# A change to a kernel

A Trainium2 kernel in raw Bass for eight cores. Each change is traced through the code before it is run; then its result is given, and at the end why.

## The inputs

From the reference program:

~~~python
D_MODEL = 1024
BATCH = 8
SEQ = 2048
DEPTH = 2
DEC_BATCH = 128
DEC_SEQ = 4
PAST_LEN = 16384
PAGE_SIZE = 128
EXPAND = 2
E_A = EXPAND * D_MODEL
HEAD_K = 128
N_HEADS_A = E_A // HEAD_K
HEAD_V = E_A // N_HEADS_A
CHUNK_A = 64
E_B = EXPAND * D_MODEL
CHUNK_B = 128
GROUP_B = 128
N_GROUPS_B = E_B // GROUP_B
N_A_LAYERS = (DEPTH + 1) // 2
N_B_LAYERS = DEPTH // 2
ALPHA = (2 * DEPTH) ** 0.25
BETA = (8 * DEPTH) ** -0.25
LN_EPS = 1e-5
kernel_name = "hgrn2_chunk_gmlp_hybrid_step"
def setup_inputs(seed: int = 0) -> dict:
    key = jax.random.key(seed)
    ks = jax.random.split(key, 16)
    nrm = jax.random.normal
    f32 = jnp.float32
    return {
        "x_prompt": nrm(ks[0], (BATCH, SEQ, D_MODEL), f32),
        "x_sample": nrm(ks[1], (DEC_BATCH, DEC_SEQ, D_MODEL), f32),
        "state_hgrn": 0.5 * nrm(ks[2], (N_A_LAYERS, DEC_BATCH, N_HEADS_A, HEAD_K, HEAD_V), f32),
        "w_in_a": nrm(ks[3], (N_A_LAYERS, D_MODEL, 4 * E_A), f32) * D_MODEL ** -0.5,
        "lb_logits_a": 0.1 * nrm(ks[4], (N_A_LAYERS + 1, N_HEADS_A * HEAD_K), f32),
        "gnorm_a": 1.0 + 0.02 * nrm(ks[5], (N_A_LAYERS, E_A), f32),
        "w_out_a": nrm(ks[6], (N_A_LAYERS, E_A, D_MODEL), f32) * (E_A ** -0.5 * BETA),
        "w_in_b": nrm(ks[7], (N_B_LAYERS, D_MODEL, 3 * E_B), f32) * D_MODEL ** -0.5,
        "lnv_g_b": 1.0 + 0.02 * nrm(ks[8], (N_B_LAYERS, E_B), f32),
        "lnv_b_b": 0.02 * nrm(ks[9], (N_B_LAYERS, E_B), f32),
        "w_s_b": nrm(ks[10], (N_B_LAYERS, N_GROUPS_B, CHUNK_B, CHUNK_B), f32) * CHUNK_B ** -0.5,
        "b_s_b": 1.0 + 0.02 * nrm(ks[11], (N_B_LAYERS, N_GROUPS_B, CHUNK_B), f32),
        "w_out_b": nrm(ks[12], (N_B_LAYERS, E_B, D_MODEL), f32) * (E_B ** -0.5 * BETA),
        "ln_g": 1.0 + 0.02 * nrm(ks[13], (DEPTH, D_MODEL), f32),
        "ln_b": 0.02 * nrm(ks[14], (DEPTH, D_MODEL), f32),
    }
~~~

## The kernel

This version passes the check below. Parts that the changes do not touch are left out, as marked.

~~~python
import math
from contextlib import ExitStack
import numpy as np
import concourse.bass as bass
import concourse.mybir as mybir
from concourse.bass_utils import run_bass_kernel_spmd
F32 = mybir.dt.float32
BF16 = mybir.dt.bfloat16
AF = mybir.ActivationFunctionType
ALU = mybir.AluOpType
NCORES = 8
D = 1024
SEQ = 2048
NS = 16
NSTOK = 64
H = 16
ALPHA = 4.0 ** 0.25
EPS = 1e-5
SETS = {"tanh": ("silu", "gelu", "exp"), "silu": ("silu",), "gelu": ("gelu",), "ln": ("nle",), "exp": ("nle", "exp")}
ENGINES = ("pe", "act", "dve", "pool", "sp")
class Buf:
    def __init__(self, name, ap, space=None, lo=0, hi=0):
# ... lines 23 to 37 left out
    def __getitem__(self, k):
        return self.ap[k]
class Bank:
    def __init__(self, ps, front):
        self.ps = ps
        self.front = front
        self.lw = None
        self.rd = []
        self.peers = [self]
        self.bank = None
        self.left = 0
        self.ops = []
    def v(self, n=512, p=128, j=0, p0=0):
        return self.ps[p0:p0 + p, self.bank * 512 + j:self.bank * 512 + j + n]
class Op:
# ... lines 53 to 58 left out
        self.dma = dma
# ... lines 60 to 64 left out
        self.port = False
# ... lines 66 to 70 left out
class Plan:
    EPOCH = 3000
    RESERVE = 3
    SLACK = 0.25
    LAT = 0.05
    TABLE = 1.28
    DMALAT = 2.0
    DMABW = 200.0e3
    def __init__(self, nc, es):
        self.nc = nc
        self.es = es
        self.ops = []
        self.nsem = 0
        self.eng = {"pe": nc.tensor, "act": nc.scalar, "dve": nc.vector, "pool": nc.gpsimd, "sp": nc.sync}
        self.order = []
    def newsem(self, tag):
        self.nsem += 1
        return self.es.enter_context(self.nc.semaphore("s%s%d" % (tag, self.nsem)))
    def rec(self, e, fns, reads, writes, cost, fset=None, dma=False, port=False):
        op = Op(len(self.ops), e, fns, cost, fset, dma)
        op.port = port or (e == "pool" and not dma)
# ... lines 92 to 119 left out
        return op
    def dma(self, q, out, in_, sbuf, load, nbytes, is_out=False, early=0, after=None):
        op = self.rec(q, [lambda eng: eng.dma_start(out=out, in_=in_)], () if load else (sbuf,),
                      (sbuf,) if load else (), 0.6 if q == "pool" else 0.15, None, True)
        op.nbytes = nbytes
        op.sbuf = sbuf
        op.is_out = is_out
        op.prio -= early
        if after is not None:
            op.deps.add(after)
        if sbuf.lastdma is not None:
            op.deps.add(sbuf.lastdma)
        sbuf.lastdma = op.i
        return op
# ... lines 134 to 213 left out
    def emit(self):
# ... lines 215 to 269 left out
        for sval, sem in fin.values():
            self.eng["sp"].wait_ge(sem, sval)
def c_act(n):
    return 0.17 + 0.00084 * n
def c_dve(n):
    return 0.14 + 0.00107 * n
def c_pool(n):
    return 0.1 + 0.0023 * n
def c_mm(n):
    return max(0.045, 0.004 + n * 0.00045)
def MM(out, lhsT, rhs, start, stop):
    return lambda t: t.matmul(out(), lhsT=lhsT, rhs=rhs, start=start, stop=stop, skip_group_check=True)
def build_nc():
    nc = bass.Bass("TRN2", target_bir_lowering=False)
    def din(name, shape):
        return nc.dram_tensor(name, list(shape), F32, kind="ExternalInput").ap()
    def dout(name, shape):
        return nc.dram_tensor(name, list(shape), F32, kind="ExternalOutput").ap()
# ... lines 288 to 293 left out
    wv = din("wv", [128, 8 * 2048])
# ... lines 295 to 297 left out
    bs = din("bs", [1, 16 * 128])
    bss = din("bss", [1, 16 * 64])
# ... lines 300 to 303 left out
    lvbc = din("lvbc", [1, 2048])
# ... lines 305 to 311 left out
    with ExitStack() as es:
        S = Plan(nc, es)
        def raw(name, shape, dt):
            return es.enter_context(nc.sbuf_tensor(name, list(shape), dt))
        def sb(name, shape, dt):
            return Buf(name, raw(name, shape, dt))
        def P(fn, reads, writes, cost):
            return S.op("pool", fn, reads, writes, cost)
        def V(fn, reads, writes, cost, port=False):
            return S.rec("dve", [fn], reads, writes, cost, port=port)
        def A(fn, reads, writes, cost, fset=None):
            return S.op("act", fn, reads, writes, cost, fset)
        def T(fns, reads, writes, cost):
            return S.rec("pe", fns, reads, writes, cost)
        S.op = lambda e, fn, reads, writes, cost, fset=None: S.rec(e, [fn], reads, writes, cost, fset)
        PS = es.enter_context(nc.psum_tensor("PS", [128, 4096], F32))
        def bank(front=False):
            return Bank(PS, front)
        xt_raw = raw("XT", [128, 8, 1024], BF16)
        XT = [Buf("XT%d" % i, xt_raw[:, :, i * 128:(i + 1) * 128]) for i in range(8)]
        XTS = sb("XTS", [128, 8, 64], BF16)
        ot_raw = raw("OT", [128, 16, 1024], BF16)
        OT = [[Buf("OT%d_%d" % (g, i), None) for i in range(8)] for g in range(16)]
        ots_raw = raw("OTS", [128, 16, 64], BF16)
        OTS = [Buf("OTS%d" % g, None) for g in range(16)]
        wh_raw = raw("WH", [128, 4, 2048], BF16)
        WH = [Buf("WH%d" % k, wh_raw[:, k, :]) for k in range(4)]
        wb_raw = raw("WBIG", [128, 8, 2048], BF16)
        WBIG = [Buf("WB%d" % k, wb_raw[:, k, :]) for k in range(8)]
        sc_raw = raw("SC", [128, 16, 128], F32)
        SC = [Buf("SC%d" % h, sc_raw[:, h, :]) for h in range(H)]
        identF = sb("identF", [128, 128], F32)
        identB = sb("identB", [128, 128], BF16)
        onesB = sb("onesB", [128, 128], BF16)
        maskU = sb("maskU", [128, 128], F32)
        maskS = sb("maskS", [64, 64], F32)
        rowsel = sb("rowsel", [64, 16], BF16)
        scm = sb("scm", [128, 65], F32)
        rmS = sb("rmS", [128, 64], F32)
        lbc = sb("lbc", [128, 5 * 16 + 8], F32)
        gnc = sb("gnc", [128, 16], F32)
        WST = sb("WST", [128, 16 * 128], BF16)
        WSM = sb("WSM", [64, 16 * 64], BF16)
        LNG = sb("LNG", [128, 1024], F32)
        LNB = sb("LNB", [128, 1024], F32)
        GB = sb("GB", [128, 2048], BF16)
        RR = sb("RR", [128, 1024], BF16)
        RRS = sb("RRS", [128, 512], BF16)
        LL = sb("LL", [128, 1024], BF16)
        SCO = [sb("SCO%d" % i, [128, 4, 128], BF16) for i in range(2)]
        ARN = 18720
        arena = raw("ARENA", [128, ARN], F32)
        space = []
        class Carver:
            def __init__(self, off=0):
                self.off = off
            def get(self, name, shape, dt):
                n = int(np.prod(shape[1:]))
                words = n if dt is F32 else (n + 1) // 2
                lo = self.off
                self.off += words
                assert self.off <= ARN, (name, self.off)
                ap = arena[:, lo:lo + words]
                if dt is BF16:
                    ap = ap.bitcast(BF16)
                if len(shape) == 3:
                    ap = ap.rearrange("p (a b) -> p a b", b=shape[2])
                return Buf(name, ap, space, lo, lo + words)
        c0v = Carver(0)
        S0 = [[c0v.get("S0_%d%d" % (k, hf), [128, 1024], F32) for hf in range(2)] for k in range(2)]
        F = {}
        def f32(nm, k):
            F[nm, k] = c0v.get("%s%d" % (nm, k), [128, 512], F32)
        def b16(nm, k):
            F[nm, k] = c0v.get("%s%d" % (nm, k), [128, 512], BF16)
# ... lines 387 to 389 left out
        VM = c0v.get("VM", [128, 2048], BF16)
# ... lines 391 to 402 left out
        for k in range(2):
# ... lines 404 to 406 left out
            b16("Tb", k)
            F["Pst", k] = c0v.get("Pst%d" % k, [128, 5, 128], F32)
        for k in range(3):
            F["gin", k] = c0v.get("gin%d" % k, [128, 8], F32)
            F["G", k] = c0v.get("G%d" % k, [128, 8], F32)
        SF = {}
        for k in range(1):
            for nm in ("tg", "lf", "C", "rs"):
                SF[nm, k] = c0v.get("s%s%d" % (nm, k), [128, 64], F32)
            for nm in ("A", "B", "Sc", "osq"):
                SF[nm, k] = c0v.get("s%s%d" % (nm, k), [128, 64], BF16)
            for nm in ("V", "Ke"):
                SF[nm, k] = c0v.get("s%s%d" % (nm, k), [128, 128], BF16)
            SF["G", k] = c0v.get("sG%d" % k, [128, 16], F32)
        c1v = Carver(0)
        VG = [c1v.get("VG%d" % k, [128, 2048], F32) for k in range(2)]
        off = c1v.off
        NG = [c1v.get("NG%d" % k, [128, 2048], BF16) for k in range(2)]
        XIN = [c1v.get("XIN%d" % k, [128, 1024], F32) for k in range(2)]
        X1 = [c1v.get("X1_%d" % k, [128, 1024], F32) for k in range(9)]
        STT = [c1v.get("st%d" % k, [128, 40], F32) for k in range(4)]
        c2v = Carver(off)
        TT = [[c2v.get("T%d_%d" % (k, j), [128, 512], F32) for j in range(2)] for k in range(4)]
        c3v = Carver(off + 2048)
        GBF = [[c3v.get("gb%d_%d" % (k, j), [128, 512], F32) for j in range(2)] for k in range(2)]
        XST = [S0[0][0], S0[0][1], S0[1][0], S0[1][1]]
        P(lambda g: g.memset(identF[:], 0.0), (), (identF,), 0.3)
        P(lambda g: g.affine_select(out=identF[:], in_=identF[:], pattern=[[-1, 128]], compare_op=ALU.not_equal,
                                    fill=1.0, base=0, channel_multiplier=1), (identF,), (identF,), 0.5)
        P(lambda g: g.tensor_copy(out=identB[:], in_=identF[:]), (identF,), (identB,), 0.3)
        P(lambda g: g.memset(onesB[:], 1.0), (), (onesB,), 0.3)
        P(lambda g: g.memset(maskU[:], 1.0), (), (maskU,), 0.3)
        P(lambda g: g.affine_select(out=maskU[:], in_=maskU[:], pattern=[[1, 128]], compare_op=ALU.is_ge,
                                    fill=0.0, base=0, channel_multiplier=-1), (maskU,), (maskU,), 0.5)
        P(lambda g: g.memset(maskS[:], 1.0), (), (maskS,), 0.3)
        mS3 = maskS[:].rearrange("p (a b) -> p a b", b=4)
        P(lambda g: g.affine_select(out=mS3, in_=mS3, pattern=[[4, 16], [1, 4]], compare_op=ALU.is_ge,
                                    fill=0.0, base=0, channel_multiplier=-1), (maskS,), (maskS,), 0.5)
        P(lambda g: g.affine_select(out=mS3, in_=mS3, pattern=[[-4, 16], [0, 4]], compare_op=ALU.is_ge,
                                    fill=0.0, base=0, channel_multiplier=1), (maskS,), (maskS,), 0.5)
        P(lambda g: g.memset(rowsel[:], 1.0), (), (rowsel,), 0.3)
        P(lambda g: g.affine_select(out=rowsel[:], in_=rowsel[:], pattern=[[-4, 16]], compare_op=ALU.is_ge,
# ... lines 449 to 459 left out
        S.dma("sp", gnc[:], gnm[:, :], gnc, True, 8192)
        V(lambda v: v.tensor_tensor(out=lbc[:, 32:48], in0=lbc[:, 0:16], in1=lbc[:, 16:32], op=ALU.subtract), (lbc,), (lbc,), 0.2)
        A(lambda a: a.activation(out=lbc[:, 32:48], in_=lbc[:, 32:48], func=AF.Tanh, scale=0.5), (lbc,), (lbc,), 0.2, "tanh")
        V(lambda v: v.tensor_scalar(out=lbc[:, 0:16], in0=lbc[:, 32:48], scalar1=0.25, scalar2=0.75, op0=ALU.mult, op1=ALU.add), (lbc,), (lbc,), 0.2)
        V(lambda v: v.tensor_scalar(out=lbc[:, 16:32], in0=lbc[:, 32:48], scalar1=-0.25, scalar2=0.25, op0=ALU.mult, op1=ALU.add), (lbc,), (lbc,), 0.2)
        V(lambda v: v.tensor_scalar(out=lbc[:, 48:64], in0=lbc[:, 32:48], scalar1=0.25, scalar2=-0.25, op0=ALU.mult, op1=ALU.add), (lbc,), (lbc,), 0.2)
        V(lambda v: v.memset(lbc[:, 80:81], EPS), (lbc,), (lbc,), 0.1)
        A(lambda a: a.activation(out=lbc[:, 64:80], in_=lbc[:, 16:32], func=AF.Ln), (lbc,), (lbc,), 0.2, "ln")
        epsc = lbc[:, 80:81]
        def lnload(l):
            S.dma("sp", LNG[:], lng[l, 0, :].partition_broadcast(128), LNG, True, 524288)
            S.dma("sp", LNB[:], lnb[l, 0, :].partition_broadcast(128), LNB, True, 524288)
        def x_tile(j, row0, stg):
            rows = 128 if j < 8 else 64
            src = xp[row0:row0 + rows, :] if j < 8 else xs[0:rows, :]
            S.dma("sp", stg[0:rows, 0:1024], src, stg, True, rows * 4096, early=400)
            transposes(j, stg, 0)
        def transposes(j, stg, which):
            rows = 128 if j < 8 else 64
            for half in range(2):
                b = bank(True)
                T([lambda t, kc=half * 4 + q, q=q, b=b: t.transpose(b.v(rows, 128, q * 128), stg[0:rows, kc * 128:(kc + 1) * 128],
                                                                   identF[0:rows, 0:rows]) for q in range(4)],
                  (stg, identF), (b,), 0.48)
                xb = XT[j] if j < 8 else XTS
                dst = xb[:, half * 4:half * 4 + 4, :]
                if half == 0:
                    A(lambda a, b=b, dst=dst: a.activation(out=dst, in_=b.v().rearrange("p (a b) -> p a b", b=128)[:, :, 0:rows], func=AF.Copy),
                      (b,), (xb,), c_act(rows * 4))
                else:
                    V(lambda v, b=b, dst=dst: v.tensor_copy(out=dst, in_=b.v().rearrange("p (a b) -> p a b", b=128)[:, :, 0:rows]),
                      (b,), (xb,), c_dve(rows * 4))
        def wia_load(h):
            for hf in range(2):
                w = WH[(h % 2) * 2 + hf]
                S.dma("pool", w[:].rearrange("p (a b) -> p a b", b=512), wia[h, :, hf * 2048:(hf + 1) * 2048].rearrange("p (a b) -> p a b", b=512),
                      w, True, 1 << 20, early=300)
        def wuz_load(g):
            w = WH[g % 4]
            S.dma("pool", w[:].rearrange("p (a b) -> p a b", b=512), wuz[g].rearrange("p (a b) -> p a b", b=512), w, True, 1 << 20, early=200)
        def wbig_load(src, k, early=0, after=None):
            w = WBIG[k]
            S.dma("pool", w[:].rearrange("p (a b) -> p a b", b=512), src[:, k * 2048:(k + 1) * 2048].rearrange("p (a b) -> p a b", b=512),
                  w, True, 1 << 20, early=early, after=after)
        def l0_front(h, N, xt, xbufs, f, samp):
            Wk = [WH[(h % 2) * 2], WH[(h % 2) * 2 + 1]]
            W3 = wh_raw[:, (h % 2) * 2:(h % 2) * 2 + 2, :].rearrange("p a (k c) -> p (a k) c", c=512)
            c0 = lbc[:, h:h + 1]
            nc1 = lbc[:, 48 + h:49 + h]
            def proj(sl):
                b = bank(True)
                T([MM(lambda b=b: b.v(N), W3[:, kc, sl * 128:(sl + 1) * 128], xt[:, kc, :], kc == 0, kc == 7) for kc in range(8)],
                  (*Wk, *xbufs), (b,), 8 * c_mm(N))
                return b
            tg, lf = f["tg"], f["lf"]
            tz = proj(1)
            A(lambda a: a.activation(out=tz.v(N), in_=tz.v(N), func=AF.Tanh, scale=-0.5), (tz,), (tz,), c_act(N), "tanh")
            tq = proj(0)
            A(lambda a: a.activation(out=tq.v(N), in_=tq.v(N), func=AF.Silu), (tq,), (tq,), c_act(N), "silu")
            b = proj(3)
            A(lambda a, b=b: a.activation(out=tg[:, 0:N], in_=b.v(N), func=AF.Silu), (b,), (tg,), c_act(N), "silu")
            A(lambda a: a.activation(out=lf[:, 0:N], in_=tz.v(N), func=AF.Ln, scale=nc1, bias=c0), (tz, lbc), (lf,), c_act(N) + 0.2, "ln")
            ntile = 1 if samp else 4
            rows = 64 if samp else 128
            b = bank(True)
            T([MM(lambda b=b, ti=ti: b.v(128, rows, ti * 128), xt[:, kc, ti * 128:ti * 128 + rows], W3[:, kc, 256:384],
                  ti == 0 and kc == 0, kc == 7) for ti in range(ntile) for kc in range(8)],
              (*Wk, *xbufs), (b,), ntile * 8 * c_mm(128))
            Vt = f["V"]
            V(lambda v, b=b: v.tensor_copy(out=Vt[0:rows, 0:ntile * 128], in_=b.v(ntile * 128, rows)), (b,), (Vt,), c_dve(ntile * 128))
            return tz, tq
        def l0_prompt(u, sbi, h, bi):
            N = 512
# ... lines 533 to 599 left out
        def l0_out(h, N, f, bo, otb, ot):
            osq, rs, tg = f["osq"], f["rs"], f["tg"]
            A(lambda a: a.activation(out=osq[:, 0:N], in_=bo.v(N), func=AF.Square), (bo,), (osq,), c_act(N))
            b = bank()
            T([MM(lambda: b.v(N), onesB[:], osq[:, 0:N], True, True)], (onesB, osq), (b,), c_mm(N))
            A(lambda a: a.activation(out=rs[:, 0:N], in_=b.v(N), func=AF.Ln, scale=1.0 / 128.0, bias=epsc), (b, lbc), (rs,), c_act(N), "ln")
            A(lambda a: a.activation(out=rs[:, 0:N], in_=rs[:, 0:N], func=AF.Exp, scale=-0.5), (rs,), (rs,), c_act(N), "exp")
            V(lambda v: v.scalar_tensor_tensor(out=rs[:, 0:N], in0=bo.v(N), scalar=gnc[:, h:h + 1], in1=rs[:, 0:N], op0=ALU.mult, op1=ALU.mult),
              (bo, gnc, rs), (rs,), c_dve(N))
            P(lambda e: e.tensor_tensor(out=ot, in0=rs[:, 0:N], in1=tg[:, 0:N], op=ALU.mult), (rs, tg), otb, c_pool(N))
        def l0_sample(h):
            N = 64
# ... lines 612 to 637 left out
            for hf in range(2):
                X = S0[k][hf]
# ... lines 640 to 643 left out
            for hf in range(2):
                X = S0[k][hf]
# ... lines 646 to 651 left out
                P(lambda e, hf=hf, X=X: e.tensor_tensor(out=X[:].rearrange("p (i v) -> p i v", v=128), in0=X[:].rearrange("p (i v) -> p i v", v=128),
                                                        in1=G[:, hf * 8:hf * 8 + 8].rearrange("p (i o) -> p i o", o=1).to_broadcast([128, 8, 128]),
                                                        op=ALU.mult), (X, G), (X,), 1.9)
                S.dma("sp", sso[h, :, hf * 1024:(hf + 1) * 1024], X[:], X, False, 1 << 19, is_out=True)
            l0_out(h, N, f, bo, (OTS[h],), ots_raw[:, h, :])
        def tile_info(ti):
            if ti < 8:
                return 128, ti * 128
            return 64, 0
        def ot_src(ti, e):
            if ti < 8:
                return ot_raw[:, e, ti * 128:(ti + 1) * 128], OT[e][ti]
            return ots_raw[:, e, :], OTS[e]
        cnt = [0]
        def ln_stats(ti, pieces, src, rows, st):
            for c, ap in enumerate(pieces):
                V(lambda v, c=c, ap=ap: v.bn_stats(out=st[0:rows, c * 6:(c + 1) * 6], in_=ap), (src,), (st,), 0.69)
            n = len(pieces)
            V(lambda v: v.bn_aggr(out=st[0:rows, 24:26], in_=st[0:rows, 0:n * 6]), (st,), (st,), 0.23)
            A(lambda a: a.activation(out=st[0:rows, 26:27], in_=st[0:rows, 25:26], func=AF.Ln, scale=1.0, bias=epsc[0:rows, :]), (st, lbc), (st,), 0.25, "ln")
            A(lambda a: a.activation(out=st[0:rows, 26:27], in_=st[0:rows, 26:27], func=AF.Exp, scale=-0.5), (st,), (st,), 0.22, "exp")
        def outproj_ln(ti, resid, dst):
            rows, _ = tile_info(ti)
            st = STT[cnt[0] % 4]
            cnt[0] += 1
            srcs = [ot_src(ti, e) for e in range(16)]
            for nh in range(2):
                b = bank(True)
                T([MM(lambda b=b: b.v(512, rows), srcs[e][0], wb_raw[:, e // 2, (e % 2) * 1024 + nh * 512:(e % 2) * 1024 + nh * 512 + 512],
                      e == 0, e == 15) for e in range(16)], (*[s[1] for s in srcs], *WBIG), (b,), 16 * c_mm(512))
                V(lambda v, b=b, nh=nh: v.scalar_tensor_tensor(out=dst[0:rows, nh * 512:(nh + 1) * 512], in0=resid[0:rows, nh * 512:(nh + 1) * 512],
                                                               scalar=ALPHA, in1=b.v(512, rows), op0=ALU.mult, op1=ALU.add),
                  (resid, b), (dst,), c_dve(512))
            ln_stats(ti, [dst[0:rows, nh * 512:(nh + 1) * 512] for nh in range(2)], dst, rows, st)
            V(lambda v: v.scalar_tensor_tensor(out=dst[0:rows, 0:1024], in0=dst[0:rows, 0:1024], scalar=st[0:rows, 24:25], in1=LNG[0:rows, :],
                                               op0=ALU.subtract, op1=ALU.mult), (dst, st, LNG), (dst,), c_dve(1024), port=True)
            V(lambda v: v.scalar_tensor_tensor(out=dst[0:rows, 0:1024], in0=dst[0:rows, 0:1024], scalar=st[0:rows, 26:27], in1=LNB[0:rows, :],
                                               op0=ALU.mult, op1=ALU.add), (dst, st, LNB), (dst,), c_dve(1024), port=True)
        itz = [0]
        def uz(g, blk, second):
            W = WH[g % 4]
            Wg = W[:].rearrange("p (k c) -> p k c", c=256)
            samp = blk == 2
            N = 64 if samp else 512
            xt = XTS[:] if samp else xt_raw[:, :, blk * 512:(blk + 1) * 512]
            xb = (XTS,) if samp else XT[blk * 4:blk * 4 + 4]
            T2, T3 = TT[itz[0] % 4]
            itz[0] += 1
# ... lines 700 to 713 left out
            else:
                P(lambda e: e.tensor_tensor(out=T2[:, 0:N], in0=T2[:, 0:N], in1=T3[:, 0:N], op=ALU.mult), (T2, T3), (T2,), c_pool(N))
                V(lambda e: e.tensor_tensor(out=ot, in0=ot, in1=T2[:, 0:N], op=ALU.mult), (*ob, T2), ob, c_dve(N), port=True)
        vcnt = [0]
        def v_tile(ti):
            rows, c0_ = tile_info(ti)
            k = vcnt[0] % 2
            vcnt[0] += 1
            vg, ng = VG[k], NG[k]
            st = STT[cnt[0] % 4]
            cnt[0] += 1
            xt = XTS[:] if ti == 8 else xt_raw[:, :, c0_:c0_ + 128]
            xb = XTS if ti == 8 else XT[ti]
            for nb in range(4):
                b = bank(True)
                T([MM(lambda b=b: b.v(512, rows), xt[:, kc, :], wb_raw[:, kc, nb * 512:(nb + 1) * 512], kc == 0, kc == 7) for kc in range(8)],
                  (xb, *WBIG), (b,), 8 * c_mm(512))
                A(lambda a, b=b, nb=nb: a.activation(out=vg[0:rows, nb * 512:(nb + 1) * 512], in_=b.v(512, rows), func=AF.Gelu_apprx_tanh),
                  (b,), (vg,), c_act(512), "gelu")
            ln_stats(ti, [vg[0:rows, nb * 512:(nb + 1) * 512] for nb in range(4)], vg, rows, st)
            V(lambda v: v.scalar_tensor_tensor(out=st[0:rows, 27:28], in0=st[0:rows, 24:25], scalar=-1.0, in1=st[0:rows, 26:27],
                                               op0=ALU.mult, op1=ALU.mult), (st,), (st,), 0.12)
            A(lambda a: a.activation(out=vg[0:rows, :], in_=vg[0:rows, :], func=AF.Identity, scale=st[0:rows, 26:27], bias=st[0:rows, 27:28]),
              (vg, st), (vg,), 1.9)
            P(lambda e: e.tensor_tensor(out=ng[0:rows, :], in0=vg[0:rows, :], in1=GB[0:rows, :], op=ALU.mult), (vg, GB), (ng,), 4.0)
            if ti == 8:
                for nb in range(4):
                    GF, BF = GBF[nb % 2]
                    S.dma("sp", GF[0:64, :], lvg[0, nb * 512:(nb + 1) * 512].partition_broadcast(64), GF, True, 131072)
                    S.dma("sp", BF[0:64, :], lvb[0, nb * 512:(nb + 1) * 512].partition_broadcast(64), BF, True, 131072)
                    P(lambda e, nb=nb, GF=GF: e.tensor_tensor(out=GF[0:64, :], in0=vg[0:64, nb * 512:(nb + 1) * 512], in1=GF[0:64, :], op=ALU.mult),
                      (vg, GF), (GF,), c_pool(512))
                    P(lambda e, GF=GF, BF=BF: e.tensor_tensor(out=GF[0:64, :], in0=GF[0:64, :], in1=BF[0:64, :], op=ALU.add), (GF, BF), (GF,), c_pool(512))
                    S.dma("sp", cvo[:, nb * 512:(nb + 1) * 512], GF[0:64, :], GF, False, 131072, is_out=True)
            tw = rows
            gpb = 512 // tw
            Ws, Rs = (WST, RR) if ti < 8 else (WSM, RRS)
            for j in range(16 // gpb):
                b = bank()
                gs = range(j * gpb, (j + 1) * gpb)
                T([MM(lambda b=b, g=g: b.v(tw, 128, (g % gpb) * tw), ng[0:rows, g * 128:(g + 1) * 128], Ws[0:rows, g * tw:(g + 1) * tw], g % gpb == 0, False)
                   for g in gs] +
                  [MM(lambda b=b, g=g: b.v(tw, 128, (g % gpb) * tw), LL[(g // 8) * 64:(g // 8) * 64 + 2, (g % 8) * 128:(g % 8 + 1) * 128],
                      Rs[(g // 8) * 64:(g // 8) * 64 + 2, (g % 8) * tw:(g % 8 + 1) * tw], False, True) for g in gs],
                  (ng, Ws, LL, Rs), (b,), 2 * gpb * c_mm(tw))
                src = lambda b=b: b.v().rearrange("p (a b) -> p a b", b=tw)
                if ti < 8:
                    ot = ot_raw[:, j * gpb:(j + 1) * gpb, c0_:c0_ + 128]
                    ob = [OT[g][ti] for g in gs]
                else:
                    ot = ots_raw[:, j * gpb:(j + 1) * gpb, :]
                    ob = [OTS[g] for g in gs]
                if j * gpb < 8:
                    V(lambda v, ot=ot, src=src: v.tensor_tensor(out=ot, in0=ot, in1=src(), op=ALU.mult), (*ob, b), ob, c_dve(512))
                else:
                    A(lambda a, ot=ot, src=src: a.activation(out=ot, in_=src(), func=AF.Copy), (b,), ob, c_act(512))
        for sbi in range(2):
            if sbi == 0:
                x_tile(0, 0, XST[0])
                wia_load(0)
                for j in range(1, 4):
# ... lines 775 to 784 left out
            for h in range(H):
# ... lines 786 to 791 left out
                if sbi == 1:
                    S.dma("sp", spo[h], SC[h][:], SC[h], False, 65536, is_out=True)
                if h // 8 == sbi:
                    l0_sample(h)
                if h + 2 < H:
                    wia_load(h + 2)
                if 1 <= h < 9:
                    wbig_load(woa, h - 1, after=mark)
                if sbi == 0 and h == 2:
                    S.dma("pool", WST[:].rearrange("p (a b) -> p a b", b=512), wst[:, :].rearrange("p (a b) -> p a b", b=512), WST, True, 1 << 20, after=mark)
                    S.dma("pool", WSM[:].rearrange("p (a b) -> p a b", b=512), wsm[:, :].rearrange("p (a b) -> p a b", b=512), WSM, True, 1 << 18, after=mark)
                    S.dma("pool", GB[:].rearrange("p (a b) -> p a b", b=512), lvg[0, :].partition_broadcast(128).rearrange("p (a b) -> p a b", b=512), GB, True, 1 << 20, after=mark)
                    P(lambda e: e.memset(LL[0:66, :], 1.0), (), (LL,), 1.0)
                    for hf in range(2):
                        S.dma("pool", RR[hf * 64 + 1:hf * 64 + 2, :], bs[0:1, hf * 1024:(hf + 1) * 1024], RR, True, 4096)
                        S.dma("pool", RRS[hf * 64 + 1:hf * 64 + 2, :], bss[0:1, hf * 512:(hf + 1) * 512], RRS, True, 2048)
                        S.dma("pool", LL[hf * 64:hf * 64 + 1, :], lvbc[0:1, hf * 1024:(hf + 1) * 1024], LL, True, 4096)
                    lnload(0)
                if sbi == 0 and h == 4:
                    W3_ = WST[:].rearrange("p (g t) -> p g t", t=128)
                    Wm3 = WSM[:].rearrange("p (g t) -> p g t", t=64)
                    for g in range(16):
                        P(lambda e, g=g: e.tensor_tensor(out=W3_[:, g, :], in0=W3_[:, g, :], in1=maskU[:], op=ALU.mult), (WST, maskU), (WST,), 0.35)
                        P(lambda e, g=g: e.tensor_tensor(out=Wm3[:, g, :], in0=Wm3[:, g, :], in1=maskS[:], op=ALU.mult), (WSM, maskS), (WSM,), 0.25)
                    V(lambda e: e.tensor_scalar(out=GB[:], in0=GB[:], scalar1=0.5, scalar2=None, op0=ALU.mult), (GB,), (GB,), 1.2)
                    V(lambda e: e.tensor_scalar(out=LL[0:66, :], in0=LL[0:66, :], scalar1=0.5, scalar2=None, op0=ALU.mult), (LL,), (LL,), 1.2)
                    for j in range(4):
                        b = bank()
                        T([MM(lambda b=b: b.v(), onesB[:], WST[:, j * 512:(j + 1) * 512], True, True)], (onesB, WST), (b,), 0.25)
                        r = (j // 2) * 64
                        A(lambda a, b=b, r=r, j=j: a.activation(out=RR[r:r + 1, (j % 2) * 512:(j % 2 + 1) * 512], in_=b.v(512, 1, 0, r), func=AF.Copy),
                          (b,), (RR,), 0.5)
                    for j in range(2):
                        b = bank()
                        T([MM(lambda b=b: b.v(), onesB[0:64, :], WSM[:, j * 512:(j + 1) * 512], True, True)], (onesB, WSM), (b,), 0.25)
                        A(lambda a, b=b, r=j * 64: a.activation(out=RRS[r:r + 1, :], in_=b.v(512, 1, 0, r), func=AF.Copy), (b,), (RRS,), 0.5)
            tiles = list(range(8)) if sbi == 0 else [0, 1, 2, 3, 8, 4, 5, 6, 7]
            for g in range(4):
                wuz_load(g)
            for n, ti in enumerate(tiles):
                rows, _ = tile_info(ti)
                xin = XIN[n % 2]
                src = xp[sbi * 1024 + ti * 128:sbi * 1024 + ti * 128 + rows, :] if ti < 8 else xs[0:rows, :]
                S.dma("sp", xin[0:rows, :], src, xin, True, rows * 4096, early=100)
                outproj_ln(ti, xin, X1[ti])
                transposes(ti, X1[ti], 1)
            lnload(1)
            for k in range(8):
                wbig_load(wv, k)
            blks = (0, 1) if sbi == 0 else (0, 2, 1)
            for g in range(8):
                for blk in blks:
                    uz(g, blk, False)
                wuz_load(g + 4)
            for ti in tiles:
# ... lines 847 to 869 left out
LAST = []
_NC_CACHE = {}
def kernel(x_prompt, x_sample, state_hgrn, w_in_a, lb_logits_a, gnorm_a, w_out_a, w_in_b, lnv_g_b, lnv_b_b,
# ... lines 873 to 879 left out
    wv = c(wb[:, 2048:4096].reshape(8, 128, 2048).transpose(1, 0, 2).reshape(128, 8 * 2048))
# ... lines 881 to 884 left out
    wsm = c(np.tile(w4[None, :, :, None, :], (16, 1, 1, 16, 1)).reshape(64, 16 * 64))
    bsr = np.asarray(b_s_b, f)[0]
    bs = c(bsr.reshape(1, 16 * 128))
# ... lines 888 to 891 left out
    bss = c(np.tile(bsr[:, 0:4], (1, 16)).reshape(1, 16 * 64))
# ... lines 893 to 896 left out
    st = np.asarray(state_hgrn, f)[0].reshape(NCORES, NS, H, 128, 128)
# ... lines 898 to 916 left out
~~~

## The check

Each version is built for the chip and then run in the instruction-level simulator with its race detector on. The run must end, and the outputs must be finite and agree with the reference within bounds. A version can fail by a data race, a semaphore race, a deadlock, NaN or inf, wrong values, a read of memory that it has not written, or a refusal by the build. The simulator fills memory that was never written with NaN and refuses most reads of bytes that still belong to an earlier tile. The race detector takes semaphore waits and drains, with what follows from them, as order. Queue order serves between TensorE's matmuls and transposes, except in the row-tile case below; on another engine it does not order a compute instruction's write after an earlier compute instruction's read, whatever the distance. It also counts as data races, when nothing orders them, two engines on one PSUM bank and 32-partition quadrant, reads included; two matmuls from different row tiles of one tiling mode into one bank and quadrant; and two Pool instructions in which different Q7 cores both read or both write the same 16 partitions, the cores being counted from each operand's start partition. A wait on an engine's compute instruction covers its earlier compute instructions. Most reads of SBUF or PSUM bytes last written under another tensor's name are refused, padding included.

## Change 1, to the kernel above

~~~diff
--- before.py
+++ after.py
@@ -357,7 +357,8 @@
         GB = sb("GB", [128, 2048], BF16)
         RR = sb("RR", [128, 1024], BF16)
         RRS = sb("RRS", [128, 512], BF16)
-        LL = sb("LL", [128, 1024], BF16)
+        LL = sb("LL", [128, 256], BF16)
+        LLS = sb("LLS", [128, 128], BF16)
         SCO = [sb("SCO%d" % i, [128, 4, 128], BF16) for i in range(2)]
         ARN = 18720
         arena = raw("ARENA", [128, ARN], F32)
@@ -419,9 +420,9 @@
                 SF[nm, k] = c0v.get("s%s%d" % (nm, k), [128, 128], BF16)
             SF["G", k] = c0v.get("sG%d" % k, [128, 16], F32)
         c1v = Carver(0)
-        VG = [c1v.get("VG%d" % k, [128, 2048], F32) for k in range(2)]
+        VG = [[c1v.get("VG%d_%d" % (k, j), [128, 512], F32) for j in range(4)] for k in range(2)]
         off = c1v.off
-        NG = [c1v.get("NG%d" % k, [128, 2048], BF16) for k in range(2)]
+        NG = [[c1v.get("NG%d_%d" % (k, j), [128, 512], BF16) for j in range(4)] for k in range(2)]
         XIN = [c1v.get("XIN%d" % k, [128, 1024], F32) for k in range(2)]
         X1 = [c1v.get("X1_%d" % k, [128, 1024], F32) for k in range(9)]
         STT = [c1v.get("st%d" % k, [128, 40], F32) for k in range(4)]
@@ -429,7 +430,9 @@
         TT = [[c2v.get("T%d_%d" % (k, j), [128, 512], F32) for j in range(2)] for k in range(4)]
         c3v = Carver(off + 2048)
         GBF = [[c3v.get("gb%d_%d" % (k, j), [128, 512], F32) for j in range(2)] for k in range(2)]
-        XST = [S0[0][0], S0[0][1], S0[1][0], S0[1][1]]
+        X1B = [c1v.get("X1B%d" % k, [128, 1024], BF16) for k in range(2)]
+        c4v = Carver(0)
+        XST = [c4v.get("XST%d" % k, [128, 1024], BF16) for k in range(4)]
         P(lambda g: g.memset(identF[:], 0.0), (), (identF,), 0.3)
         P(lambda g: g.affine_select(out=identF[:], in_=identF[:], pattern=[[-1, 128]], compare_op=ALU.not_equal,
                                     fill=1.0, base=0, channel_multiplier=1), (identF,), (identF,), 0.5)
@@ -472,23 +475,19 @@
         def x_tile(j, row0, stg):
             rows = 128 if j < 8 else 64
             src = xp[row0:row0 + rows, :] if j < 8 else xs[0:rows, :]
-            S.dma("sp", stg[0:rows, 0:1024], src, stg, True, rows * 4096, early=400)
+            S.dma("pool", stg[0:rows, :].rearrange("p (a b) -> p a b", b=512), src.rearrange("p (a b) -> p a b", b=512), stg, True, rows * 4096, early=400)
             transposes(j, stg, 0)
         def transposes(j, stg, which):
             rows = 128 if j < 8 else 64
-            for half in range(2):
-                b = bank(True)
-                T([lambda t, kc=half * 4 + q, q=q, b=b: t.transpose(b.v(rows, 128, q * 128), stg[0:rows, kc * 128:(kc + 1) * 128],
-                                                                   identF[0:rows, 0:rows]) for q in range(4)],
-                  (stg, identF), (b,), 0.48)
-                xb = XT[j] if j < 8 else XTS
-                dst = xb[:, half * 4:half * 4 + 4, :]
-                if half == 0:
-                    A(lambda a, b=b, dst=dst: a.activation(out=dst, in_=b.v().rearrange("p (a b) -> p a b", b=128)[:, :, 0:rows], func=AF.Copy),
-                      (b,), (xb,), c_act(rows * 4))
-                else:
-                    V(lambda v, b=b, dst=dst: v.tensor_copy(out=dst, in_=b.v().rearrange("p (a b) -> p a b", b=128)[:, :, 0:rows]),
-                      (b,), (xb,), c_dve(rows * 4))
+            b = bank(True)
+            bb = lambda: b.v().bitcast(BF16)
+            T([lambda t, kc=kc: t.transpose(bb()[:, kc * 128:kc * 128 + rows], stg[0:rows, kc * 128:(kc + 1) * 128], identB[0:rows, 0:rows])
+               for kc in range(8)], (stg, identB), (b,), 0.48)
+            xb = XT[j] if j < 8 else XTS
+            A(lambda a: a.activation(out=xb[:, 0:4, :], in_=bb()[:, 0:512].rearrange("p (a b) -> p a b", b=128)[:, :, 0:rows], func=AF.Copy),
+              (b,), (xb,), c_act(rows * 4))
+            V(lambda v: v.tensor_copy(out=xb[:, 4:8, :], in_=bb()[:, 512:1024].rearrange("p (a b) -> p a b", b=128)[:, :, 0:rows]),
+              (b,), (xb,), c_dve(rows * 4))
         def wia_load(h):
             for hf in range(2):
                 w = WH[(h % 2) * 2 + hf]
@@ -499,8 +498,11 @@
             S.dma("pool", w[:].rearrange("p (a b) -> p a b", b=512), wuz[g].rearrange("p (a b) -> p a b", b=512), w, True, 1 << 20, early=200)
         def wbig_load(src, k, early=0, after=None):
             w = WBIG[k]
-            S.dma("pool", w[:].rearrange("p (a b) -> p a b", b=512), src[:, k * 2048:(k + 1) * 2048].rearrange("p (a b) -> p a b", b=512),
-                  w, True, 1 << 20, early=early, after=after)
+            if src is wv:
+                part = src[:, :].rearrange("p (k c) -> p k c", c=2048)[:, (k % 2) * 4:(k % 2) * 4 + 4, (k // 2) * 512:(k // 2 + 1) * 512]
+            else:
+                part = src[:, :].rearrange("p (e f) -> p e f", f=1024)[:, (k % 4) * 4:(k % 4) * 4 + 4, (k // 4) * 512:(k // 4 + 1) * 512]
+            S.dma("pool", w[:].rearrange("p (a b) -> p a b", b=512), part, w, True, 1 << 20, early=early, after=after)
         def l0_front(h, N, xt, xbufs, f, samp):
             Wk = [WH[(h % 2) * 2], WH[(h % 2) * 2 + 1]]
             W3 = wh_raw[:, (h % 2) * 2:(h % 2) * 2 + 2, :].rearrange("p a (k c) -> p (a k) c", c=512)
@@ -664,8 +666,8 @@
             return ots_raw[:, e, :], OTS[e]
         cnt = [0]
         def ln_stats(ti, pieces, src, rows, st):
-            for c, ap in enumerate(pieces):
-                V(lambda v, c=c, ap=ap: v.bn_stats(out=st[0:rows, c * 6:(c + 1) * 6], in_=ap), (src,), (st,), 0.69)
+            for c, (pb, ap) in enumerate(pieces):
+                V(lambda v, c=c, ap=ap: v.bn_stats(out=st[0:rows, c * 6:(c + 1) * 6], in_=ap), (pb,), (st,), 0.69)
             n = len(pieces)
             V(lambda v: v.bn_aggr(out=st[0:rows, 24:26], in_=st[0:rows, 0:n * 6]), (st,), (st,), 0.23)
             A(lambda a: a.activation(out=st[0:rows, 26:27], in_=st[0:rows, 25:26], func=AF.Ln, scale=1.0, bias=epsc[0:rows, :]), (st, lbc), (st,), 0.25, "ln")
@@ -677,12 +679,12 @@
             srcs = [ot_src(ti, e) for e in range(16)]
             for nh in range(2):
                 b = bank(True)
-                T([MM(lambda b=b: b.v(512, rows), srcs[e][0], wb_raw[:, e // 2, (e % 2) * 1024 + nh * 512:(e % 2) * 1024 + nh * 512 + 512],
-                      e == 0, e == 15) for e in range(16)], (*[s[1] for s in srcs], *WBIG), (b,), 16 * c_mm(512))
+                T([MM(lambda b=b: b.v(512, rows), srcs[e][0], wb_raw[:, nh * 4 + e // 4, (e % 4) * 512:(e % 4) * 512 + 512],
+                      e == 0, e == 15) for e in range(16)], (*[s[1] for s in srcs], *WBIG[nh * 4:nh * 4 + 4]), (b,), 16 * c_mm(512))
                 V(lambda v, b=b, nh=nh: v.scalar_tensor_tensor(out=dst[0:rows, nh * 512:(nh + 1) * 512], in0=resid[0:rows, nh * 512:(nh + 1) * 512],
                                                                scalar=ALPHA, in1=b.v(512, rows), op0=ALU.mult, op1=ALU.add),
                   (resid, b), (dst,), c_dve(512))
-            ln_stats(ti, [dst[0:rows, nh * 512:(nh + 1) * 512] for nh in range(2)], dst, rows, st)
+            ln_stats(ti, [(dst, dst[0:rows, nh * 512:(nh + 1) * 512]) for nh in range(2)], dst, rows, st)
             V(lambda v: v.scalar_tensor_tensor(out=dst[0:rows, 0:1024], in0=dst[0:rows, 0:1024], scalar=st[0:rows, 24:25], in1=LNG[0:rows, :],
                                                op0=ALU.subtract, op1=ALU.mult), (dst, st, LNG), (dst,), c_dve(1024), port=True)
             V(lambda v: v.scalar_tensor_tensor(out=dst[0:rows, 0:1024], in0=dst[0:rows, 0:1024], scalar=st[0:rows, 26:27], in1=LNB[0:rows, :],
@@ -726,23 +728,23 @@
             xb = XTS if ti == 8 else XT[ti]
             for nb in range(4):
                 b = bank(True)
-                T([MM(lambda b=b: b.v(512, rows), xt[:, kc, :], wb_raw[:, kc, nb * 512:(nb + 1) * 512], kc == 0, kc == 7) for kc in range(8)],
-                  (xb, *WBIG), (b,), 8 * c_mm(512))
-                A(lambda a, b=b, nb=nb: a.activation(out=vg[0:rows, nb * 512:(nb + 1) * 512], in_=b.v(512, rows), func=AF.Gelu_apprx_tanh),
-                  (b,), (vg,), c_act(512), "gelu")
-            ln_stats(ti, [vg[0:rows, nb * 512:(nb + 1) * 512] for nb in range(4)], vg, rows, st)
-            V(lambda v: v.scalar_tensor_tensor(out=st[0:rows, 27:28], in0=st[0:rows, 24:25], scalar=-1.0, in1=st[0:rows, 26:27],
-                                               op0=ALU.mult, op1=ALU.mult), (st,), (st,), 0.12)
-            A(lambda a: a.activation(out=vg[0:rows, :], in_=vg[0:rows, :], func=AF.Identity, scale=st[0:rows, 26:27], bias=st[0:rows, 27:28]),
-              (vg, st), (vg,), 1.9)
-            P(lambda e: e.tensor_tensor(out=ng[0:rows, :], in0=vg[0:rows, :], in1=GB[0:rows, :], op=ALU.mult), (vg, GB), (ng,), 4.0)
+                T([MM(lambda b=b: b.v(512, rows), xt[:, kc, :], wb_raw[:, nb * 2 + kc // 4, (kc % 4) * 512:(kc % 4) * 512 + 512], kc == 0, kc == 7) for kc in range(8)],
+                  (xb, *WBIG[nb * 2:nb * 2 + 2]), (b,), 8 * c_mm(512))
+                A(lambda a, b=b, nb=nb: a.activation(out=vg[nb][0:rows, :], in_=b.v(512, rows), func=AF.Gelu_apprx_tanh),
+                  (b,), (vg[nb],), c_act(512), "gelu")
+            ln_stats(ti, [(vg[nb], vg[nb][0:rows, :]) for nb in range(4)], None, rows, st)
+            for nb in range(4):
+                V(lambda v, nb=nb: v.tensor_scalar(out=vg[nb][0:rows, :], in0=vg[nb][0:rows, :], scalar1=st[0:rows, 24:25], scalar2=st[0:rows, 26:27],
+                                                   op0=ALU.subtract, op1=ALU.mult), (vg[nb], st), (vg[nb],), 0.4, port=True)
+                P(lambda e, nb=nb: e.tensor_tensor(out=ng[nb][0:rows, :], in0=vg[nb][0:rows, :], in1=GB[0:rows, nb * 512:(nb + 1) * 512], op=ALU.mult),
+                  (vg[nb], GB), (ng[nb],), 1.05)
             if ti == 8:
                 for nb in range(4):
                     GF, BF = GBF[nb % 2]
                     S.dma("sp", GF[0:64, :], lvg[0, nb * 512:(nb + 1) * 512].partition_broadcast(64), GF, True, 131072)
                     S.dma("sp", BF[0:64, :], lvb[0, nb * 512:(nb + 1) * 512].partition_broadcast(64), BF, True, 131072)
-                    P(lambda e, nb=nb, GF=GF: e.tensor_tensor(out=GF[0:64, :], in0=vg[0:64, nb * 512:(nb + 1) * 512], in1=GF[0:64, :], op=ALU.mult),
-                      (vg, GF), (GF,), c_pool(512))
+                    P(lambda e, nb=nb, GF=GF: e.tensor_tensor(out=GF[0:64, :], in0=vg[nb][0:64, :], in1=GF[0:64, :], op=ALU.mult),
+                      (vg[nb], GF), (GF,), c_pool(512))
                     P(lambda e, GF=GF, BF=BF: e.tensor_tensor(out=GF[0:64, :], in0=GF[0:64, :], in1=BF[0:64, :], op=ALU.add), (GF, BF), (GF,), c_pool(512))
                     S.dma("sp", cvo[:, nb * 512:(nb + 1) * 512], GF[0:64, :], GF, False, 131072, is_out=True)
             tw = rows
@@ -751,11 +753,15 @@
             for j in range(16 // gpb):
                 b = bank()
                 gs = range(j * gpb, (j + 1) * gpb)
-                T([MM(lambda b=b, g=g: b.v(tw, 128, (g % gpb) * tw), ng[0:rows, g * 128:(g + 1) * 128], Ws[0:rows, g * tw:(g + 1) * tw], g % gpb == 0, False)
+                if ti < 8:
+                    p0 = (j // 2) * 64
+                    Ls, Rj = LL[p0:p0 + 5, (j % 2) * 128:(j % 2 + 1) * 128], RR[p0:p0 + 5, (j % 2) * 512:(j % 2 + 1) * 512]
+                else:
+                    Ls, Rj = LLS[j * 64:j * 64 + 9, :], RRS[j * 64:j * 64 + 9, :]
+                T([MM(lambda b=b, g=g: b.v(tw, 128, (g % gpb) * tw), ng[g // 4][0:rows, (g % 4) * 128:(g % 4 + 1) * 128], Ws[0:rows, g * tw:(g + 1) * tw], g % gpb == 0, False)
                    for g in gs] +
-                  [MM(lambda b=b, g=g: b.v(tw, 128, (g % gpb) * tw), LL[(g // 8) * 64:(g // 8) * 64 + 2, (g % 8) * 128:(g % 8 + 1) * 128],
-                      Rs[(g // 8) * 64:(g // 8) * 64 + 2, (g % 8) * tw:(g % 8 + 1) * tw], False, True) for g in gs],
-                  (ng, Ws, LL, Rs), (b,), 2 * gpb * c_mm(tw))
+                  [MM(lambda b=b: b.v(), Ls, Rj, False, True)],
+                  (*[ng[q] for q in sorted({g // 4 for g in gs})], Ws, LL, LLS, Rs), (b,), gpb * c_mm(tw) + c_mm(512))
                 src = lambda b=b: b.v().rearrange("p (a b) -> p a b", b=tw)
                 if ti < 8:
                     ot = ot_raw[:, j * gpb:(j + 1) * gpb, c0_:c0_ + 128]
@@ -801,12 +807,20 @@
                     S.dma("pool", WST[:].rearrange("p (a b) -> p a b", b=512), wst[:, :].rearrange("p (a b) -> p a b", b=512), WST, True, 1 << 20, after=mark)
                     S.dma("pool", WSM[:].rearrange("p (a b) -> p a b", b=512), wsm[:, :].rearrange("p (a b) -> p a b", b=512), WSM, True, 1 << 18, after=mark)
                     S.dma("pool", GB[:].rearrange("p (a b) -> p a b", b=512), lvg[0, :].partition_broadcast(128).rearrange("p (a b) -> p a b", b=512), GB, True, 1 << 20, after=mark)
-                    P(lambda e: e.memset(LL[0:66, :], 1.0), (), (LL,), 1.0)
-                    for hf in range(2):
-                        S.dma("pool", RR[hf * 64 + 1:hf * 64 + 2, :], bs[0:1, hf * 1024:(hf + 1) * 1024], RR, True, 4096)
-                        S.dma("pool", RRS[hf * 64 + 1:hf * 64 + 2, :], bss[0:1, hf * 512:(hf + 1) * 512], RRS, True, 2048)
-                        S.dma("pool", LL[hf * 64:hf * 64 + 1, :], lvbc[0:1, hf * 1024:(hf + 1) * 1024], LL, True, 4096)
-                    lnload(0)
+                    P(lambda e: e.memset(LL[:], 1.0), (), (LL,), 0.4)
+                    P(lambda e: e.memset(LLS[:], 1.0), (), (LLS,), 0.4)
+                    for j in range(4):
+                        S.dma("pool", LL[(j // 2) * 64:(j // 2) * 64 + 4, (j % 2) * 128:(j % 2 + 1) * 128],
+                              lvbc[0, j * 512:(j + 1) * 512].rearrange("(a b) -> a b", b=128), LL, True, 2048)
+                    for j in range(2):
+                        S.dma("pool", LLS[j * 64:j * 64 + 8, :], lvbc[0, j * 1024:(j + 1) * 1024].rearrange("(a b) -> a b", b=128), LLS, True, 4096)
+                    P(lambda e: e.memset(LNG[:], 0.0), (), (LNG,), 1.0)
+                    for p0 in (0, 64):
+                        for c_, w in ((0, 128), (512, 64)):
+                            nb_ = 512 // w
+                            m3 = LNG[:, c_:c_ + 512].rearrange("p (a b) -> p a b", b=w)
+                            P(lambda e, m3=m3, nb_=nb_, w=w, p0=p0: e.affine_select(out=m3, in_=m3, pattern=[[-1, nb_], [0, w]], compare_op=ALU.not_equal,
+                                                                                  fill=1.0, base=-p0, channel_multiplier=1), (LNG,), (LNG,), 0.6)
                 if sbi == 0 and h == 4:
                     W3_ = WST[:].rearrange("p (g t) -> p g t", t=128)
                     Wm3 = WSM[:].rearrange("p (g t) -> p g t", t=64)
@@ -814,17 +828,25 @@
                         P(lambda e, g=g: e.tensor_tensor(out=W3_[:, g, :], in0=W3_[:, g, :], in1=maskU[:], op=ALU.mult), (WST, maskU), (WST,), 0.35)
                         P(lambda e, g=g: e.tensor_tensor(out=Wm3[:, g, :], in0=Wm3[:, g, :], in1=maskS[:], op=ALU.mult), (WSM, maskS), (WSM,), 0.25)
                     V(lambda e: e.tensor_scalar(out=GB[:], in0=GB[:], scalar1=0.5, scalar2=None, op0=ALU.mult), (GB,), (GB,), 1.2)
-                    V(lambda e: e.tensor_scalar(out=LL[0:66, :], in0=LL[0:66, :], scalar1=0.5, scalar2=None, op0=ALU.mult), (LL,), (LL,), 1.2)
+                    V(lambda e: e.tensor_scalar(out=LL[0:69, :], in0=LL[0:69, :], scalar1=0.5, scalar2=None, op0=ALU.mult), (LL,), (LL,), 0.3)
+                    V(lambda e: e.tensor_scalar(out=LLS[0:73, :], in0=LLS[0:73, :], scalar1=0.5, scalar2=None, op0=ALU.mult), (LLS,), (LLS,), 0.3)
                     for j in range(4):
                         b = bank()
                         T([MM(lambda b=b: b.v(), onesB[:], WST[:, j * 512:(j + 1) * 512], True, True)], (onesB, WST), (b,), 0.25)
                         r = (j // 2) * 64
-                        A(lambda a, b=b, r=r, j=j: a.activation(out=RR[r:r + 1, (j % 2) * 512:(j % 2 + 1) * 512], in_=b.v(512, 1, 0, r), func=AF.Copy),
-                          (b,), (RR,), 0.5)
+                        V(lambda v, b=b, r=r, j=j: v.tensor_tensor(out=RR[r:r + 5, (j % 2) * 512:(j % 2 + 1) * 512], in0=b.v(512, 5, 0, r),
+                                                                   in1=LNG[r:r + 5, 0:512], op=ALU.mult), (b, LNG), (RR,), 0.7)
                     for j in range(2):
                         b = bank()
                         T([MM(lambda b=b: b.v(), onesB[0:64, :], WSM[:, j * 512:(j + 1) * 512], True, True)], (onesB, WSM), (b,), 0.25)
-                        A(lambda a, b=b, r=j * 64: a.activation(out=RRS[r:r + 1, :], in_=b.v(512, 1, 0, r), func=AF.Copy), (b,), (RRS,), 0.5)
+                        V(lambda v, b=b, r=j * 64: v.tensor_tensor(out=RRS[r:r + 9, :], in0=b.v(512, 9, 0, r), in1=LNG[r:r + 9, 512:1024], op=ALU.mult),
+                          (b, LNG), (RRS,), 0.7)
+                    for j in range(4):
+                        r = (j // 2) * 64 + 4
+                        S.dma("pool", RR[r:r + 1, (j % 2) * 512:(j % 2 + 1) * 512], bs[0:1, j * 512:(j + 1) * 512], RR, True, 2048)
+                    for j in range(2):
+                        S.dma("pool", RRS[j * 64 + 8:j * 64 + 9, :], bss[0:1, j * 512:(j + 1) * 512], RRS, True, 2048)
+                    lnload(0)
             tiles = list(range(8)) if sbi == 0 else [0, 1, 2, 3, 8, 4, 5, 6, 7]
             for g in range(4):
                 wuz_load(g)
@@ -834,7 +856,9 @@
                 src = xp[sbi * 1024 + ti * 128:sbi * 1024 + ti * 128 + rows, :] if ti < 8 else xs[0:rows, :]
                 S.dma("sp", xin[0:rows, :], src, xin, True, rows * 4096, early=100)
                 outproj_ln(ti, xin, X1[ti])
-                transposes(ti, X1[ti], 1)
+                xbt = X1B[n % 2]
+                A(lambda a, ti=ti, rows=rows, xbt=xbt: a.activation(out=xbt[0:rows, :], in_=X1[ti][0:rows, :], func=AF.Copy), (X1[ti],), (xbt,), c_act(1024))
+                transposes(ti, xbt, 1)
             lnload(1)
             for k in range(8):
                 wbig_load(wv, k)
~~~

### Trace

1. Hunks in order.
- LL shrinks to [128,256]; new LLS [128,128].
- VG and NG become four 512-column Bufs each.
- New X1B (bf16, after STT); XST is now four bf16 Bufs at arena words 0..2048.
- x_tile loads through the pool queue with a cast; transposes go bf16, all eight into one bank.
- wbig_load reorders the wv and woa blocks.
- ln_stats takes (Buf, ap) pairs.
- outproj_ln uses new wb_raw indices and narrower WBIG reads.
- v_tile: new indices, normalisation by DVE tensor_scalar, Pool product per block.
- Mixing: one bias matmul of K=5 or K=9 per bank.
- Setup at h==2: LL and LLS loads, LNG used as a mask.
- Setup at h==4: RR and RRS built by DVE, bias DMAs, `lnload(0)` moved here.
- X1 is copied to X1B before the transposes.

2. Arena space, in words. VG 4096, NG 2048 (6144), XIN 2048 (8192), X1 9216 (17408), STT 160 (17568), X1B 1024 (18592). 18592 <= ARN 18720, so the assert holds. TT covers 4096..8192 and GBF 6144..8192 as before. Outside the arena, LL plus LLS fall from 2048 to 768 bytes per partition.

3. XST. Each Buf is 512 words, so the four overlap S0[0][0] and S0[0][1] under other names. All are views of the single tensor ARENA and are registered in `space` with lo and hi. The alias handling sits in `__init__` and `rec`, which are left out. x_tile writes `stg[0:rows, :]` in full before the transposes read it. In lines 775 to 784, also left out, XST is presumably passed only to x_tile. The Trainium skill, DMA: Bandwidth & Descriptors, ties a cast during DMA to the GpSimd queue, and the queue is "pool". Rows of 512 elements are contiguous. Legal.

4. Bf16 transposes. `bb()` is [128,1024] bf16, 2048 bytes, one bank. kc=0 writes columns 0..rows, kc=7 writes 896..896+rows. Input and identB are both bf16, and a transpose writes the input dtype. Runs have even length (128 or 64) and start at byte 256·kc, so each element lands at its own address. For rows=64 the readers slice `[:, :, 0:rows]`, so the unwritten columns 64..127 of each block are never read. Rounding x to bf16 before the transpose gives the same values as rounding in the copy.

5. Two engines on one bank? Before, ACT read the half-0 bank and DVE the half-1 bank. Now both list `(b,)` as read. The Trainium skill, PSUM — Partial Sum Buffer, states that two engines on one bank and quadrant collide even for reads at disjoint columns. Both ops also list `(xb,)` as written, so the DVE copy is a second writer of the Buf the ACT copy wrote. That write-after-write edge, through the Buf's last-writer record (Bank carries `lw`), puts a cross-engine wait between them. `rec` is left out; the printed write sets close the suspicion.

6. wv layout. Block k holds kc = (k%2)·4+a at columns (k//2)·512. v_tile reads `wb_raw[:, nb*2 + kc//4, (kc%4)*512:...]`. nb=0, kc=0: block 0, a=0. nb=2, kc=5: block 5, k%2=1, a=1, kc 5, columns 1024.. = nb·512. nb=3, kc=7: block 7, a=3, columns 1536... The read set `WBIG[nb*2:nb*2+2]` matches.

7. woa layout. The old read `wb_raw[:, e//2, (e%2)*1024+...]` shows woa as [e,1024]. Block k holds e = (k%4)·4+a at columns (k//4)·512. nh=1, e=9: block 6, k%4=2, a=1, e 9, columns 512... nh=0, e=15: block 3, a=3. Consistent. The layer-1 load in lines 847 to 869 is left out; any source other than wv takes the else branch that outproj_ln expects.

8. Normalisation. (vg − mean)·rstd equals the old vg·rstd − mean·rstd. Both pointer scalars are fp32 columns of st, starting at partition 0 like vg. In place with exact overlap. It reads st after the Exp, declared `(vg[nb], st)`. Its DVE neighbours are bn_aggr and the next block, on separate Bufs. The removed ACT op carried only vg and st edges, which the new ops declare. `ng[g//4][:, (g%4)*128...]` for g=13 is global column 1664 = 13·128.

9. LL contents. j=0: rows 0..3, columns 0..127, groups 0..3. j=1: rows 0..3, columns 128..255, groups 4..7. j=3: rows 64..67, groups 12..15. Rows 4 and 68 keep 1.0 from the memset, and `LL[0:69]` halves all of them. LLS: rows 0..7 and 64..71 hold the groups, rows 8 and 72 the ones, `LLS[0:73]` halves them. The memsets cover the whole tiles, so every read byte is written.

10. Mask in LNG. The select value is −p0 + p − a; fill 1.0 where it is zero, as in identF. p0=0: row a is 1 in block a. p0=64: row 64+a; rows 0..7 give a nonzero value and keep their content. Rows 4 and 68 stay 0 in columns 0..511 (a<=3), rows 8 and 72 in columns 512..1023 (a<=7). All five Pool ops span 128 partitions from partition 0, so each core keeps its 16, and they chain on LNG.

11. RR and RRS. The ones matmul fills all 128 partitions with column sums. `RR[r:r+5]` becomes block-diagonal sums plus a zero row; PSUM input, LNG and output all start at r in {0,64}, one PSUM input only. The DMA then overwrites row r+4 with `bs[j*512...]`, groups 4j..4j+3, recorded after the DVE writes on RR. RRS likewise with row 8 and 8 groups of 64. `lnload(0)` is recorded after the six mask reads with LNG as its written Buf, and outproj_ln first reads LNG after the head loop.

12. Bias matmul. out[c, a·tw+t] = 0.5·lvb[g,c]·colsum[g,t] + 0.5·bs[g,t], the old sum. Only `g % gpb == 0` sets start; it clears the bank's bits, later groups overwrite their own columns, and the 512-column matmul adds on all. Row tiles? The bias operands start at partition 0 or 64 with K=5 or 9, so a tile of at most 32 rows. The Ws matmuls have K=128 or 64, another tiling mode. Only one small-K matmul enters each bank use, so no two row tiles of one mode meet there; reuse of a bank lies behind its evacuation.

13. X1B. ACT writes `xbt[0:rows]`, the transposes read the same rows; slot n%2 reuse carries the declared read on `stg`. Words 17568..18592 may alias layer-0 Bufs and are in `space`.

14. Weighing. No printed line shows a certain fault. Possible ones, ranked: the shared bank of step 5 as a race, then alias ordering of XST and X1B in unseen code, then a builder check on the bf16 PSUM view. The riskiest new access is the ACT and DVE pair on one bank, closed by `(b,), (xb,)` on both ops. The version is expected to pass.

Verdict before the run: it passes the check (chance of passing: 77 in 100).

### Result

The version passed the check. It also gave the right result on a Trainium2 chip.

## Why change 1 passed

A near version failed with a data race:

~~~text
RaceCondition: Serialization hazard (Pool instruction with Q7 core 0 reading SBUF partitions 64-79 then Pool instruction with Q7 core 4 reading SBUF partitions 64-79): the earlier instruction is Pool instruction #37 and engine Pool is only synchronized with Pool instructions through #36 when the current instruction issues; two Q7 cores both reading, or both writing, the same 16 SBUF partitions at the same time can corrupt data and hang the Pool engine (seen on trn2 hardware). Make the Pool engine wait for the earlier instruction's completion before it issues the current one.
Earlier instruction:
[cut]
~~~

From that version to this one (the hunks that bear on the fault; one other is left out):

~~~diff
--- before.py
+++ after.py
@@ -815,11 +815,11 @@
                     for j in range(2):
                         S.dma("pool", LLS[j * 64:j * 64 + 8, :], lvbc[0, j * 1024:(j + 1) * 1024].rearrange("(a b) -> a b", b=128), LLS, True, 4096)
-                    P(lambda e: e.memset(LNG[0:73, :], 0.0), (), (LNG,), 1.0)
+                    P(lambda e: e.memset(LNG[:], 0.0), (), (LNG,), 1.0)
                     for p0 in (0, 64):
-                        for c_, r, w in ((0, 5, 128), (512, 9, 64)):
+                        for c_, w in ((0, 128), (512, 64)):
                             nb_ = 512 // w
-                            m3 = LNG[p0:p0 + r, c_:c_ + 512].rearrange("p (a b) -> p a b", b=w)
-                            P(lambda e, m3=m3, nb_=nb_, w=w: e.affine_select(out=m3, in_=m3, pattern=[[-1, nb_], [0, w]], compare_op=ALU.not_equal,
-                                                                           fill=1.0, base=0, channel_multiplier=1), (LNG,), (LNG,), 0.6)
+                            m3 = LNG[:, c_:c_ + 512].rearrange("p (a b) -> p a b", b=w)
+                            P(lambda e, m3=m3, nb_=nb_, w=w, p0=p0: e.affine_select(out=m3, in_=m3, pattern=[[-1, nb_], [0, w]], compare_op=ALU.not_equal,
+                                                                                  fill=1.0, base=-p0, channel_multiplier=1), (LNG,), (LNG,), 0.6)
                 if sbi == 0 and h == 4:
                     W3_ = WST[:].rearrange("p (g t) -> p g t", t=128)
~~~

The delicate place is the block-diagonal mask built on Pool in LNG. The near version sliced `m3 = LNG[p0:p0 + r, c_:c_ + 512]`. With p0 = 64 that operand starts at partition 64. The check counts Q7 cores from the operand's start partition, so core 0 reads partitions 64-79.

That matches the message: "Q7 core 0 reading SBUF partitions 64-79", then core 4 reading the same group, with Pool synchronized only through #36 while the earlier instruction is #37. The instruction text is cut, but of the Pool compute instructions printed only the `affine_select` with p0 = 64 starts at partition 64, and the diff removes that start; it is the earlier of the pair. The later one starts at partition 0 and reaches partition 64; the printed part of the message does not name it. The rule goes by 16-partition group, so the `(LNG,), (LNG,)` chain does not order it against Pool work on other Bufs.

This version uses `m3 = LNG[:, c_:c_ + 512]` with `base=-p0`. The operand starts at partition 0, core 4 keeps 64-79, and −p0 + p − a still vanishes at row p0 + a.

The rule comes from the check and the message. The near version on a chip: not run.

The trace in hindsight. No step's conclusion is found false, but one clause of step 8 does not hold: `bn_aggr` is not on a separate Buf, since it writes `st[0:rows, 24:26]` and the new `tensor_scalar` reads `st[0:rows, 24:25]`. The declared read of `st`, with the Ln and Exp between them, carries that order. Step 10 decided it: the memset and four selects on LNG start at partition 0. It named the start partition as the guard but missed that the hazard reaches Pool instructions on other Bufs, and step 14 left it out of its ranking, naming the shared bank as riskiest. Step 3 rested on the left-out alias handling and guessed the use of XST ("presumably"); step 5 rested on the left-out `rec`; step 7 on the left-out layer-1 load; steps 12 and 13 on unseen bank reuse and alias edges. The pass settles these for this schedule, along with the builder's acceptance of the bf16 PSUM view; the chip run confirms the values.

To carry over. When a change adds a Pool compute instruction, check the start partition of each operand: a slice starting at 64 puts core 0 on partitions 64-79 and, where both read or both write them, conflicts with an unordered Pool instruction that reaches them from partition 0, whatever Buf it names. A full-height operand with the offset carried in `base` keeps each core on its own 16 partitions.
